# A change to a kernel

A Trainium2 kernel in raw Bass. Each change is traced through the code before it is run; then its result is given, and at the end why.

## The inputs

From the reference program:

~~~python
D_MODEL = 1024
BATCH = 1
SEQ = 2048
DEPTH = 1
DEC_BATCH = 8
DEC_SEQ = 8
PAST_LEN = 2048
PAGE_SIZE = 128
CONV_DIM = 1024
CONV_WIDTH = 3
N_HEADS = 8
N_KV_HEADS = 2
HEAD_DIM = 128
ATT_DIM = N_HEADS * HEAD_DIM
N_IDX_HEADS = 8
IDX_DIM = 64
TOPK_MAX = 256
Q_BLOCK = 128
EPS = 1e-6
NEG_INF = -1e30
kernel_name = "gated_conv_dsa_parallel_hybrid_step"
_drawn_inputs = setup_inputs
def setup_inputs(seed: int = 0) -> dict:
    key = jax.random.key(seed)
    ks = jax.random.split(key, 24)
    f32 = jnp.float32
    n_pages = PAST_LEN // PAGE_SIZE
    n_used = DEC_BATCH * n_pages
    n_phys = n_used + max(1, n_used // 4)
    p_cols = int(sum(_proj_sizes()))
    page_table = jax.random.permutation(ks[0], n_phys)[:n_used].reshape(DEC_BATCH, n_pages).astype(jnp.int32)
    nrm = lambda k, shape, s: jax.random.normal(k, shape, f32) * s
    return {
        "x_prompt": nrm(ks[1], (BATCH, SEQ, D_MODEL), 1.0),
        "x_sample": nrm(ks[2], (DEC_BATCH, DEC_SEQ, D_MODEL), 1.0),
        "c_prompt": nrm(ks[3], (BATCH, D_MODEL), 1.0),
        "c_sample": nrm(ks[4], (DEC_BATCH, D_MODEL), 1.0),
        "cache_k": nrm(ks[5], (DEPTH, n_phys, PAGE_SIZE, N_KV_HEADS, HEAD_DIM), 1.0),
        "cache_v": nrm(ks[6], (DEPTH, n_phys, PAGE_SIZE, N_KV_HEADS, HEAD_DIM), 1.0),
        "cache_kidx": nrm(ks[7], (DEPTH, n_phys, PAGE_SIZE, IDX_DIM), 1.0),
        "state_conv": nrm(ks[8], (DEPTH, DEC_BATCH, CONV_WIDTH - 1, CONV_DIM), 1.0),
        "page_table": page_table,
        "norm_g": 1.0 + nrm(ks[9], (DEPTH, D_MODEL), 0.05),
        "w_mod": nrm(ks[10], (DEPTH, D_MODEL, 3 * D_MODEL), 0.5 * D_MODEL ** -0.5),
        "b_mod": nrm(ks[11], (DEPTH, 3 * D_MODEL), 0.02),
        "w_in": nrm(ks[12], (DEPTH, D_MODEL, p_cols), D_MODEL ** -0.5),
        "conv_w": nrm(ks[13], (DEPTH, CONV_WIDTH, CONV_DIM), CONV_WIDTH ** -0.5),
        "q_norm": 1.0 + nrm(ks[14], (DEPTH, HEAD_DIM), 0.05),
        "k_norm": 1.0 + nrm(ks[15], (DEPTH, HEAD_DIM), 0.05),
        "w_proj_a": nrm(ks[16], (DEPTH, CONV_DIM, D_MODEL), CONV_DIM ** -0.5),
        "w_proj_b": nrm(ks[17], (DEPTH, ATT_DIM, D_MODEL), ATT_DIM ** -0.5),
        "w_out": nrm(ks[18], (DEPTH, D_MODEL, D_MODEL), D_MODEL ** -0.5),
    }
def setup_inputs(seed=0):
    import zlib
    import numpy as np
    out = dict(_drawn_inputs(seed))
    spreads = {}
    factors = {'cache_k': 6.474, 'cache_v': 5.188, 'cache_kidx': 5.534, 'q_norm': 8.0}
    for name, (base, spread) in spreads.items():
        noise = np.random.default_rng([zlib.crc32(name.encode()), seed]).standard_normal(out[name].shape)
        drawn = base * np.exp(spread * noise) if base else spread * noise
        out[name] = __import__('jax').numpy.asarray(drawn.astype(out[name].dtype))
    for name, factor in factors.items():
        out[name] = (out[name] * factor).astype(out[name].dtype)
    return out
~~~

## The kernel

This version passes the check below. Parts that the changes do not touch are left out, as marked.

~~~python
from contextlib import ExitStack
import numpy as np
import concourse.bass as bass
from concourse import mybir
F32, F32R = mybir.dt.float32, mybir.dt.float32r
BF16, F16 = mybir.dt.bfloat16, mybir.dt.float16
U32, I32 = mybir.dt.uint32, mybir.dt.int32
ALU = mybir.AluOpType
ACT = mybir.ActivationFunctionType
AX_X = mybir.AxisListType.X
P = 128
D = 1024
SEQ = 2048
# ... lines 14 to 16 left out
PAST = NPAGES * PAGE
RUN = PAST // P
PER_PAGE = PAGE // RUN
HEADS, KV, HD = 8, 2, 128
IH, ID = 8, 64
TOPK = 256
EPS = 1e-6
NEG = -1e30
TILE = 512
TILES = SEQ // TILE
BLOCKS = TILE // P
# ... lines 28 to 42 left out
PROJ_B = [(n, f) for f in range(KC) for n in ("uh", "uc", "ub", "za")] \
# ... lines 44 to 56 left out
    def mark(self, *event):
        self.n += self.by
        self.values[event] = self.n
        return self.sem, self.by
# ... lines 61 to 63 left out
    def at(self, *event):
        return self.sem, self.values[event] if self.known else 1
    def end(self):
        return self.sem, max(self.values.values(), default=1)
def program(nc, ins, outs, plan):
# ... lines 69 to 78 left out
        at = cursor[0]
# ... lines 80 to 82 left out
    def at(name, shape, dt, offset):
        return nc.alloc_sbuf_tensor_at(name, shape, dt, offset=offset)
    def own(name, shape, dt=F32):
# ... lines 86 to 91 left out
    KIH = at("KIH", [P, SEQ], F32R, rKH)
    KIL = at("KIL", [P, SEQ], F32R, rKL)
    HTH = at("HTH", [P, KC, TILE], F32R, rH)
    HTL = at("HTL", [P, KC, TILE], F32R, rH + 16384)
    LP = at("LP", [P, 2, 2, SEQ], F32, rH)
    BBH = at("BBH", [P, KC, TILE], F32R, rH)
    BBL = at("BBL", [P, KC, TILE], F32R, rH + 16384)
# ... lines 99 to 108 left out
    BAH = at("BAH", [P, KC, TILE], F32R, rB)
    BAL = at("BAL", [P, KC, TILE], F32R, rB + 16384)
# ... lines 111 to 119 left out
    MGH = at("MGH", [P, KC, TILE], F32R, rS)
    MGL = at("MGL", [P, KC, TILE], F32R, rS + 16384)
# ... lines 122 to 124 left out
    T = [at(f"T{i}", [P, TILE], F32, rT + 2048 * i) for i in range(5)]
# ... lines 126 to 129 left out
    JUNK = at("JUNK", [P, PAST + NS], BF16, rJ)
    RB = [at(f"RB{i}", [P, 256], F32, rJ + 1024 * i) for i in range(2)]
    DG = [at(f"DG{i}", [P, 256], F32, rJ + 2048 + 1024 * i) for i in range(2)]
    GT = own("GT", [P, TILE], F16)
    BD = own("BD", [P, TILE], F16)
# ... lines 135 to 142 left out
    PFX = own("PFX", [P, TILE])
# ... lines 144 to 148 left out
    LO, HI, MID, CNT, NEED, ABS = (small(24 + 6 * i, 5) for i in range(6))
    PM = small(60, 16).rearrange("p (u h c) -> p u h c", u=2, h=2)
    NM = small(76, 4).rearrange("p (u h) -> p u h", u=2)
    SUM = small(80, 4).rearrange("p (u h) -> p u h", u=2)
# ... lines 153 to 216 left out
    biased, conv_t, conv_store, constants_v, xs_mod = (
        signal(n) for n in ("biased", "conv_t", "conv_store", "constants_v", "xs_mod"))
# ... lines 219 to 224 left out
    by_slot = lambda row: row.rearrange("t (q i) -> t i q", i=RUN)
    SAMPLE_ITEMS = NSEQ * 4 // 2
    sample_groups = lambda i: [divmod(n, 4) for n in (2 * i, 2 * i + 1)] if 0 <= i < SAMPLE_ITEMS else []
    AFTER_PAGES = range(len(PROJ_A) + len(PROJ_B), len(PROJ_A) + len(PROJ_B) + 3)
# ... lines 229 to 240 left out
    dve_step, pool_step, act_step = signal("dve_step"), signal("pool_step"), signal("act_step")
# ... lines 242 to 250 left out
    idx_done, relu, scored, causal, mask = (signal(n) for n in ("idx_done", "relu", "scored", "causal", "mask"))
# ... lines 252 to 267 left out
    q_scratch = nc.dram_tensor("q_scratch", [TILES, P, HEADS, TILE], F32).ap()
    gb_scratch = nc.dram_tensor("gb_scratch", [TILES, KC, P, TILE], F32).ap()
    ma_scratch = nc.dram_tensor("ma_scratch", [TILES, KC, P, TILE], F32).ap()
    def width(i):
        return (i + 1) * P
    def pieces(w):
        return [(c, min(TILE, w - c)) for c in range(0, w, TILE)]
# ... lines 275 to 282 left out
    UNITS = [(b, pr) for b in range(BLOCKS) for pr in range(HEADS // 2)]
    PT_USES = [(t, u, c) for t in range(TILES) for u, (b, pr) in enumerate(UNITS) for c in range((BLOCKS * t + b + 2) // 2)]
    PT_NUMBER = {use: n for n, use in enumerate(PT_USES)}
    p_use = lambda *use: PT_NUMBER[use]
    p_slot = lambda *use: PT_NUMBER[use] % 3
    on_act = lambda c: c < ACT_COPIES
    p_copied = lambda t, u, c: (p_copy_a if on_act(c) else p_copy).at(t, u, c)
    def p_free(engine, t, u, c):
        before = p_use(t, u, c) - 3
# ... lines 292 to 297 stand in the diff
    last_part = lambda t: parts(t)[-1]
    block = ctx.enter_context(nc.Block())
    @block.sync
    def _(sp):
        def load_w(j):
            if j >= len(GEMMS):
# ... lines 304 to 319 left out
        def row(name):
            a = ins[name]
            return a.rearrange("a (k p) -> (a k) p", p=P)
        for a, n, src in ((0, 8, row("norm_g")), (8, 24, row("b_mod")),
# ... lines 324 to 341 left out
        def store_a(t, i):
# ... lines 343 to 352 left out
            if n == "v":
                sp.wait_ge(*a_done.at(t, i, "P"))
                sp.dma_start(outs["v_prompt"][0, 0, r, f].rearrange("(b p) d -> p b d", p=P),
                             V[:, BLOCKS * t:BLOCKS * (t + 1), f * HD:(f + 1) * HD]).then_inc(*v_out.mark(t, f))
# ... lines 357 to 386 left out
        for t in range(TILES):
            first = t * (len(GEMMS) // TILES)
# ... lines 389 to 416 left out
            sp.wait_ge(*(k_whole.at(t) if t + 1 < TILES else qk.at(t, len(UNITS) - 1)))
# ... lines 418 to 457 left out
    def _(act):
        def link(ins_):
            ins_.then_inc(*act_step.mark(act_step.n))
            act.wait_ge(act_step.sem, act_step.n)
        def split_high(j):
            if j < len(GEMMS):
                act.wait_ge(*w_in_[j % 3].at(j))
                act.activation(WH[j % 3][:, :, :], WR[j % 3][:, :, :], ACT.Copy).then_inc(*w_high.mark(j))
        act.wait_ge(*rows_in.at("all"))
        act.activation(C9[:, :], C9[:, :], ACT.Silu).then_inc(*silu_c.mark())
        def norm(t):
# ... lines 469 to 472 left out
            act.activation(JUNK[:, 0:D], XN[:, b, :], ACT.Square, accum_out=SS[:, b:b + 1]).then_inc(*sumsq.mark(t, "P"))
            if t == 0:
                act.wait_ge(*sumsq.at(t, "P"))
                act.activation(JUNK[0:NS, 0:D], sXN[:, :], ACT.Square, accum_out=NEED[0:NS, 0:1]).then_inc(*sumsq.mark(t, "S"))
# ... lines 477 to 480 left out
        def modulate(t):
            if t == 0:
                act.wait_ge(*mod_ready.at("AM"))
            for k in range(KC):
# ... lines 485 to 489 left out
                act.activation(T[3 + k % 2][:, :], ps[bank("x_t", t, k)][:, :], ACT.Identity,
                               bias=MOD[:, k, 0:1], scale=AM[:, k, 0:1]).then_inc(*x_mod.mark(t, k))
# ... lines 492 to 496 left out
        def evac_a(t, i, j):
            parts_out(t, j)
            n, f = PROJ_A[i]
            for p in parts(t):
# ... lines 501 to 516 left out
                else:
                    act.activation(dst, src, ACT.Copy).then_inc(*evac.mark(j, p))
# ... lines 519 to 531 left out
        def index_relu(t):
            act.wait_ge(*a_done.at(t, len(PROJ_A) - 1, last_part(t)))
            for b in index_blocks(t):
                for h in range(IH):
                    for c, n in pieces(width(BLOCKS * t + b)):
# ... lines 537 to 543 left out
        def conv_taps(f):
            for p in parts(t):
                act.wait_ge(*u_ready.at(t, f, p))
                for w in (2, 1, 0):
# ... lines 548 to 554 left out
                    ins_ = act.activation(dst, src, ACT.Copy, scale=COL[:, 32 + 8 * w + f:33 + 8 * w + f])
                ins_.then_inc(*taps.mark(t, f, p))
        def branch_high(f):
            for p in parts(t):
# ... lines 559 to 565 left out
                if p == "P":
                    act.activation(BAH[:, f, :], T[0][:, :], ACT.Copy).then_inc(*ba_high.mark(t, f, p))
                else:
                    act.activation(sBAH[:, f, :], sT[0][:, :], ACT.Copy).then_inc(*ba_high.mark(t, f, p))
        def evac_b(t, i, j):
            parts_out(t, j)
            n, f = PROJ_B[i]
            for p in parts(t):
# ... lines 574 to 577 left out
                func = ACT.Copy
# ... lines 579 to 605 left out
        def duplicate(s):
            if s < NSEQ:
# ... lines 608 to 610 left out
                act.activation(sKX[s % 2][:, :, :].rearrange("p i (c d) -> p i c d", c=2),
                               sKR[s % 2][:, :, :].unsqueeze(2).to_broadcast([P, RUN, 2, ID]), ACT.Copy).then_inc(*kx_dup.mark(s))
        def sample_keys(i):
            if i % 2 == 0 and i < SAMPLE_ITEMS:
                duplicate(i // 2 + 1)
            for s, c in sample_groups(i):
# ... lines 617 to 620 left out
                act.activation(sKPH[n % 2][:, :], ps[bank("kx", s, c)][:, :], ACT.Copy).then_inc(*kx_high.mark(s, c))
        def sample_scores_out():
            for c in range(5):
                act.wait_ge(*s_score_t.at(c))
                src = ps[bank("sst", c)][0:NS, :]
                if c < 4:
                    ins_ = act.activation(by_slot(sSC[:, 0:PAST])[:, 4 * c:4 * c + 4, :], src.rearrange("t (i q) -> t i q", i=4), ACT.Copy)
# ... lines 628 to 638 stand in the diff
        def sample_attention():
            for u in PAIRS:
                for c in range(5):
                    n = TILE if c < 4 else NS
                    act.wait_ge(*s_bx.at(u, c))
                    if u:
                        act.wait_ge(*s_logits.at(u - 1))
                    act.activation(sBX[:, c * TILE:c * TILE + n], ps[c][:, 0:n], ACT.Copy).then_inc(*s_bx_copy.mark(u, c))
                for m, (e, kv, c) in enumerate(KEY_GROUPS):
# ... lines 648 to 652 left out
                    act.activation(sKPT[:, c * TILE:(c + 1) * TILE], ps[5 + m % 2][:, :], ACT.Copy).then_inc(*s_kt_copy.mark(u, m))
                act.wait_ge(*s_logits.at(u))
                act.activation(sL[:, :], sL[:, :], ACT.Exp, bias=NM[:, 0, 0:1], accum_out=SUM[:, 0, 0:1]).then_inc(*s_exp.mark(u))
                for c in range(5):
                    act.wait_ge(*s_pt.at(u, c))
                    if c < 4:
                        ins_ = act.activation(sPT[:, 4 * c:4 * c + 4, :], ps[5 + c % 2][:, :].rearrange("p (a b) -> p a b", a=4), ACT.Copy)
                    else:
                        ins_ = act.activation(sPTN[:, :], ps[5][0:NS, 0:P], ACT.Copy)
                    ins_.then_inc(*s_pt_copy.mark(u, c))
                act.wait_ge(*s_rb.at(u))
                act.activation(RB[0][:, 0:P], ps[7][:, P:2 * P], ACT.Copy).then_inc(*rb_copy.mark("S", u))
        def key_high(t, f):
# ... lines 666 to 668 left out
            act.activation(KHIGH[:, kv, cols], KT[:, kv, cols], ACT.Copy).then_inc(*k_high.mark(t, f))
        def query_high(t, u):
            act.wait_ge(*q_in[u % 2].at(t, u))
            act.activation(QHIGH[u % 2][:, :, :], QU[u % 2][:, :, :], ACT.Copy).then_inc(*q_high.mark(t, u))
        def attend(t):
            for u in range(len(UNITS) + 1):
                if u < len(UNITS):
                    w = width(BLOCKS * t + UNITS[u][0])
                    for hh in range(2):
                        act.wait_ge(*row_max.at(t, u, hh))
                        row = LP[:, u % 2, hh, 0:w]
                        ins_ = act.activation(row, row, ACT.Exp, bias=NM[:, u % 2, hh:hh + 1],
                                              accum_out=SUM[:, u % 2, hh:hh + 1])
                        ins_.then_inc(*expd.mark(t, u, hh))
                if u >= 1:
# ... lines 684 to 687 left out
                    act.activation(RB[v % 2][:, :], ps[6 + v % 2][:, 256:512], ACT.Copy).then_inc(*rb_copy.mark(t, v))
                if u + 2 < len(UNITS):
                    query_high(t, u + 2)
                if t == 0 and u in (4, 5):
                    split_high(AFTER_PAGES[u - 4])
                if u < len(UNITS):
                    n = BLOCKS * t + UNITS[u][0] + 1
                    for c in range((n + 1) // 2):
                        if on_act(c):
                            act.wait_ge(*p_t.at(t, u, c))
                            if u == 0 and c == 0:
                                act.wait_ge(*ma_out[0].at(t, KC - 2))
                                act.wait_ge(*ma_out[1].at(t, KC - 1))
                            p_free(act, t, u, c)
# ... lines 702 to 707 stand in the diff
                act.wait_ge(*(attn_z.at(t, UNITS[-1]) if p == "P" else s_attn_z.at()))
            for k in range(KC):
                act.activation(BBH[:, k, :], BB[:, k, :], ACT.Copy).then_inc(*bb_high.mark(t, k, "P"))
                if t == 0:
                    act.activation(sBBH[:, k, :], sBB[:, k, :], ACT.Copy).then_inc(*bb_high.mark(t, k, "S"))
        def evac_c(t, n, f, j):
            parts_out(t, j)
            for p in parts(t):
# ... lines 716 to 718 left out
                if n == "pb":
                    if f >= 2:
                        act.wait_ge(*mg_ready.at(t, f - 2, p))
                    act.activation((T if p == "P" else sT)[3 + f % 2][:, :], src, ACT.Copy).then_inc(*evac.mark(j, p))
                elif p == "P":
                    if f >= 2:
                        act.wait_ge(*y_t.at(t, f - 2, p))
                    act.activation(T[1 + f % 2][:, :], src, ACT.Copy, scale=MOD[:, 16 + f, 0:1]).then_inc(*evac.mark(j, p))
                else:
                    if f >= 2:
                        act.wait_ge(*y_t.at(t, f - 2, p))
                    act.activation(sYT[f % 2][:, :], src, ACT.Copy).then_inc(*evac.mark(j, p))
# ... lines 731 to 734 left out
        for t in range(TILES):
            j = len(GEMMS) // TILES * t
            for i in range(len(PROJ_A)):
                split_high(j + 2)
                evac_a(t, i, j)
                if i:
                    root_a(t, i - 1)
                j += 1
            root_a(t, len(PROJ_A) - 1)
            index_relu(t)
# ... lines 745 to 750 stand in the diff
                evac_b(t, i, j)
                if n == "ub":
                    conv_taps(f)
                if n == "uh" and f:
                    branch_high(f - 1)
                if n == "za" and f == KC - 1:
                    branch_high(f)
                for quarter in key_quarters(n, f):
                    key_high(t, quarter)
                if t == 0:
                    sample_keys(i)
# ... lines 762 to 770 stand in the diff
                query_high(t, 0)
                query_high(t, 1)
            attend(t)
            attn_high(t)
            for f in range(KC):
                split_high(j + 2)
                evac_c(t, "pb", f, j)
                if f == 4 and t + 1 < TILES:
                    norm(t + 1)
                j += 1
            if t + 1 < TILES:
# ... lines 782 to 786 left out
            if t == 0:
                act.wait_ge(*conv_t.at("S"))
                for h in range(2):
                    ins_ = act.activation(sCO[:, h * TILE:(h + 1) * TILE], ps[bank("conv", "S", h)][0:2 * NSEQ, :], ACT.Copy)
                ins_.then_inc(*conv_store.mark("S"))
        act.wait_ge(*conv_t.at("P"))
        for h in range(2):
            ins_ = act.activation(CO[:, h * TILE:(h + 1) * TILE], ps[bank("conv", "P", h)][0:2, :], ACT.Copy)
        ins_.then_inc(*conv_store.mark("P"))
    @block.tensor
    def _(pe):
# ... lines 798 to 810 left out
        def turn(out, in_):
            n = in_.shape[0]
# ... lines 813 to 816 left out
        turn(ps[4][:, 0:58], ROWS[:, :]).then_inc(*prep_t.mark("rows"))
# ... lines 818 to 844 left out
        freed[4] = prep_c.at("rows")
# ... lines 846 to 848 left out
        def turn_x(t):
            pe.wait_ge(*xnorm.at(t, last_part(t)))
            for k in range(KC):
                b = aux("x_t", t, k)
                for blk in range(BLOCKS):
# ... lines 854 to 862 left out
        def products(j):
# ... lines 864 to 876 left out
            hi, lo = {"pa": (BAH, BAL), "pb": (BBH, BBL), "wo": (MGH, MGL)}.get(n, (HTH, HTL))
# ... lines 878 to 897 left out
        def after_a(t, i, j):
            n, f = PROJ_A[i]
            for p in parts(t):
                m, blocks = (TILE, BLOCKS) if p == "P" else (NS, 1)
                src = (AS if p == "P" else sAS)[:, i % 8, :]
                rows = m // blocks
# ... lines 904 to 932 left out
        def turn_keys(t, i):
# ... lines 934 to 936 left out
            for p in parts(t):
                pe.wait_ge(*kt_ready.at(t, f, p))
                b = aux("kT", t, f, p)
                blocks, rows = (BLOCKS, P) if p == "P" else (1, NS)
# ... lines 941 to 995 left out
        def sample_attention():
            for u in PAIRS:
                for c in range(5):
                    n = TILE if c < 4 else NS
                    pe.wait_ge(*biased.at(0, "S"))
                    claim(c)
                    rows = by_slot(sSC[:, 0:PAST])[:, 4 * c:4 * c + 4, :] if c < 4 else sSC[:, PAST:PAST + NS]
                    mm(ps[c][:, 0:n], sSEL[u // 2][:, u % 2, :], rows).then_inc(*s_bx.mark(u, c))
# ... lines 1004 to 1170 left out
    def _(dve):
        def link(ins_):
            ins_.then_inc(*dve_step.mark(dve_step.n))
            dve.wait_ge(dve_step.sem, dve_step.n)
        dve.wait_ge(*prep_t.at("rows"))
        link(dve.tensor_copy(COL[:, :], ps[4][:, 0:58]))
        dve.tensor_scalar(COL[:, 56:57], COL[:, 56:57], float(HD) ** -0.5, None, ALU.mult).then_inc(*prep_c.mark("rows"))
# ... lines 1178 to 1197 left out
        def norm(t):
            for p in parts(t):
# ... lines 1200 to 1205 left out
                dve.tensor_scalar(v, s, 1.0 / D, EPS, ALU.mult, ALU.add).then_inc(*var.mark(t, p))
# ... lines 1207 to 1225 left out
        def modulate(t):
            for k in range(KC):
                dve.wait_ge(*x_mod.at(t, k))
                if t and k == 0:
                    dve.wait_ge(*product.at(len(GEMMS) // TILES * t - KC - 1, last_part(t - 1)))
                dve.tensor_copy(HTH[:, k, :], T[3 + k % 2][:, :]).then_inc(*h_high.mark(t, k, "P"))
            if t == 0:
# ... lines 1233 to 1237 left out
                dve.tensor_tensor(tmp, tmp, bc(MOD[:, 0:8, :]), ALU.add).then_inc(*xs_mod.mark())
                dve.wait_ge(*xs_mod.at())
                dve.tensor_copy(sHTH[:, :, :], T[0][:, :].rearrange("p (k t) -> p k t", k=KC)).then_inc(*h_high.mark(t, "S"))
        def item_a(t, i, j):
            n, f = PROJ_A[i]
            for p in parts(t):
                prompt = p == "P"
                m, blocks = (TILE, BLOCKS) if prompt else (NS, 1)
                rows = m // blocks
                src = (AS if prompt else sAS)[:, i % 8, :]
                if n == "ki":
                    dve.wait_ge(*evac.at(j, p))
                    hi, lo = (KIH, KIL) if prompt else (sKIH, sKIL)
# ... lines 1251 to 1301 left out
                elif n == "v":
                    dve.wait_ge(*aux_done.at(t, i, p))
                    b = bank("aux", t, i, p)
                    if prompt:
                        ins_ = dve.tensor_copy(V[:, BLOCKS * t:BLOCKS * (t + 1), f * HD:(f + 1) * HD],
                                               ps[b][:, :].rearrange("p (b d) -> p b d", b=BLOCKS))
# ... lines 1308 to 1310 left out
                else:
                    dve.wait_ge(*evac.at(j, p))
                    hi = (T[1] if prompt else sT[1])[:, 0:m]
# ... lines 1314 to 1316 left out
                    link(dve.tensor_copy(hi.bitcast(F32R), src))
                    for e in range(2):
                        half = slice(e * ID, (e + 1) * ID)
                        dve.tensor_copy(q[0:ID, 2 * f + e, :], src[half])
                        ins_ = dve.tensor_tensor(q[ID:2 * ID, 2 * f + e, :], src[half], hi[half], ALU.subtract)
                    ins_.then_inc(*a_done.mark(t, i, p))
        relus = [0]
        def weigh(t):
            for blk in index_blocks(t):
                runs = pieces(width(BLOCKS * t + blk))
                for h in range(IH):
                    for c, n in runs:
# ... lines 1329 to 1331 left out
                        dst = scores(t)[:, blk, c:c + n]
                        x = T[1 + r % 4][:, 0:n]
                        w = WI[:, blk, h:h + 1]
                        if h == 0:
                            dve.tensor_scalar(dst, x, w, None, ALU.mult).then_inc(*scored.mark(r))
                        else:
                            dve.wait_ge(*scored.at(r - len(runs)))
                            dve.scalar_tensor_tensor(dst, x, w, dst, ALU.mult, ALU.add).then_inc(*scored.mark(r))
        def sample_index():
            def weigh_pages(s, c):
                n = 4 * s + c
                dve.wait_ge(*s_idx.at(s, c))
                rl = PFX[:, 4 * NS * (n % 2):4 * NS * (n % 2 + 1)]
                link(dve.scalar_tensor_tensor(
                    rl.rearrange("p (g x) -> p g x", g=4), ps[bank("sidx", s, c)][:, 0:4 * NS].rearrange("p (g x) -> p g x", g=4), 0.0,
                    sWR[:, s, :, :].rearrange("p h t -> p (h t)").unsqueeze(1).to_broadcast([P, 4, NS]), ALU.max, ALU.mult))
                dve.tensor_reduce(sST[:, 4 * c:4 * c + 4, s * NNEW:(s + 1) * NNEW],
                                  rl.rearrange("p (g h t) -> p g t h", g=4, h=IH), AX_X, ALU.add).then_inc(*s_sum.mark(s, c))
            for s in range(NSEQ):
                for c in range(4):
                    n = 4 * s + c
                    dve.wait_ge(*kx_high.at(s, c))
                    dve.tensor_tensor(sKPL[n % 2][:, :], ps[bank("kx", s, c)][:, :], sKPH[n % 2][:, :].bitcast(F32), ALU.subtract
# ... lines 1355 to 1361 left out
            link(dve.tensor_scalar(PFX[:, :], ps[bank("snew")][:, :], 0.0, None, ALU.max))
            link(dve.tensor_tensor(v4(PFX[:, :]), v4(PFX[:, :]), sWR[:, :, :, :].rearrange("p s h t -> p h s t"), ALU.mult))
            dve.tensor_reduce(sST[0:NS, NPAGES, :], PFX[0:NS, :].rearrange("p (h t) -> p t h", h=IH), AX_X, ALU.add
                              ).then_inc(*s_sum.mark("new"))
        def select(t):
            rows = [(scores(t)[:, b, 0:width(BLOCKS * t + b)], P, b, b) for b in index_blocks(t)]
            if t == 0:
                rows.append((sSC[:, :], NS, 4, "S"))
            k = len(rows)
            c0 = rows[0][2]
            cs = slice(c0, rows[-1][2] + 1)
            if t == 0:
                link(dve.memset(ABS[:, :], 1.0))
                link(dve.memset(CNT[:, :], 0.0))
                dve.wait_ge(*s_bx_copy.at("sc", 4))
            dve.wait_ge(*scored.at(relus[0] - 1))
            for row, n, c, name in rows:
                ins_ = dve.tensor_reduce(ABS[0:n, c:c + 1], row, AX_X, ALU.max, apply_absolute_value=True)
# ... lines 1380 to 1382 left out
            link(dve.tensor_scalar(HI[:, cs], ABS[:, cs], 1.0 + 2.0 ** -20, 1e-25, ALU.mult, ALU.add))
            link(dve.tensor_scalar(LO[:, cs], HI[:, cs], -1.0, None, ALU.mult))
            link(dve.memset(MID[:, cs], 0.0))
            dve.wait_ge(*causal.at(t))
            for step in range(STEPS):
                for row, n, c, name in rows:
                    link(dve.tensor_scalar(JUNK[0:n, 0:row.shape[1]], row, MID[0:n, c:c + 1], 0.0, ALU.is_ge, ALU.add,
                                           accum_out=CNT[0:n, c:c + 1]))
                dve.tensor_scalar(GE[:, cs], CNT[:, cs], float(TOPK), None, ALU.is_ge)
                link(dve.tensor_scalar(LT[:, cs], CNT[:, cs], float(TOPK), None, ALU.is_lt))
                dve.copy_predicated(LO[:, cs], GE[:, cs], MID[:, cs])
                link(dve.copy_predicated(HI[:, cs], LT[:, cs], MID[:, cs]))
# ... lines 1395 to 1413 stand in the diff
                dve.wait_ge(*s_qk.at(u, "new"))
                if u:
                    dve.wait_ge(*s_pt.at(u - 1, 4))
                for c in range(5):
                    n = TILE if c < 4 else NS
                    ins_ = dve.tensor_tensor_reduce(sL[:, c * TILE:c * TILE + n], ps[c][:, 0:n], sBX[:, c * TILE:c * TILE + n],
                                                    1.0, -3e38, ALU.add, ALU.max, LO[:, c:c + 1])
                link(ins_)
                dve.tensor_reduce(NM[:, 0, 0:1], LO[:, 0:5], AX_X, ALU.max, negate=True).then_inc(*s_logits.mark(u))
# ... lines 1423 to 1426 left out
                dve.tensor_scalar(DG[0][:, 0:P], ident[:, :], RIN[:, 0, 0:1], None, ALU.mult).then_inc(*s_dg.mark(u))
                dve.wait_ge(*rb_copy.at("S", u))
                for kv in range(KV):
                    rows = lambda ap: ap.rearrange("p (s k g t) -> p s k g t", s=2, k=KV, g=4)[:, :, kv]
                    ins_ = dve.tensor_tensor(
                        sBB[:, 4 * kv:4 * kv + 4, 2 * u * NNEW:2 * (u + 1) * NNEW].rearrange("p g (s t) -> p s g t", s=2),
                        rows(ps[7][:, 0:P]), rows(RB[0][:, 0:P]), ALU.mult)
                ins_.then_inc(*s_attn.mark(u))
        def mask_logits(t, u):
            blk, pr = UNITS[u]
            runs = pieces(width(BLOCKS * t + blk))
            if u >= 2:
                dve.wait_ge(*pv.at(t, u - 2))
            if pr == 0:
                dve.wait_ge(*(biased if blk in index_blocks(t) else causal).at(t, blk))
            for hh in range(2):
                for x, (c, n) in enumerate(runs):
                    dve.wait_ge(*qk.at(t, u, hh, c))
                    ins_ = dve.tensor_tensor_reduce(LP[:, u % 2, hh, c:c + n], ps[bank("qk", t, u, hh, c)][:, 0:n],
                                                    scores(t)[:, blk, c:c + n], 1.0, -3e38, ALU.add, ALU.max,
                                                    PM[:, u % 2, hh, x:x + 1])
                    ins_.then_inc(*logits.mark(t, u, hh, c))
                dve.wait_ge(*logits.at(t, u, hh, runs[-1][0]))
                dve.tensor_reduce(NM[:, u % 2, hh:hh + 1], PM[:, u % 2, hh, 0:len(runs)], AX_X, ALU.max, negate=True
                                  ).then_inc(*row_max.mark(t, u, hh))
        def finish(t, u):
            blk, pr = UNITS[u]
            dve.wait_ge(*rb_copy.at(t, u))
            dve.tensor_tensor(BB[:, 2 * pr:2 * pr + 2, blk * P:(blk + 1) * P],
                              ps[6 + u % 2][:, 0:256].rearrange("p (h q) -> p h q", h=2),
                              RB[u % 2][:, :].rearrange("p (h q) -> p h q", h=2), ALU.mult).then_inc(*attn.mark(t, u))
        def attend(t):
            dve.wait_ge(*gate_mul.at(t, KC - 1, "P"))
            dve.wait_ge(*product.at(len(GEMMS) // TILES * t + len(PROJ_A) + len(PROJ_B) - 1, last_part(t)))
            mask_logits(t, 0)
            for u in range(len(UNITS)):
# ... lines 1463 to 1468 left out
                for hh in range(2):
                    ins_ = dve.tensor_scalar(DG[u % 2][:, hh * P:(hh + 1) * P], ident[:, :], RIN[:, u % 2, hh:hh + 1], None, ALU.mult)
                ins_.then_inc(*diag.mark(t, u))
                n = BLOCKS * t + UNITS[u][0] + 1
                for c in range((n + 1) // 2):
                    if on_act(c):
                        continue
                    dve.wait_ge(*p_t.at(t, u, c))
                    p_free(dve, t, u, c)
                    m = 256 * min(2, n - 2 * c)
# ... lines 1479 to 1484 stand in the diff
                x = (T if p == "P" else sT)[3 + f % 2][:, :]
                gate = (GB if p == "P" else sGB)[:, f, :]
                dve.wait_ge(*evac.at(j, p))
                if p == "P":
                    dve.wait_ge(*gb_in[f % 2].at(t, f))
                link(dve.tensor_tensor(x, x, gate, ALU.mult))
                if p == "P":
                    dve.wait_ge(*ma_in[f % 2].at(t, f))
                link(dve.tensor_tensor(x, x, T[1 + f % 2][:, :] if p == "P" else sMA[:, f, :], ALU.add))
                dve.tensor_copy((MGH if p == "P" else sMGH)[:, f, :], x).then_inc(*merged.mark(t, f, p))
        def residual(t, f):
            for p in parts(t):
                dve.wait_ge(*y_t.at(t, f, p))
                b = bank("y", t, f, p)
                if p == "P":
# ... lines 1500 to 1502 left out
                    dve.tensor_tensor(YO[f % 2][:, :, :].rearrange("p b d -> p (b d)"), ps[b][:, :],
                                      XR[f % 2][:, :, :].rearrange("p b d -> p (b d)"), ALU.add).then_inc(*y_sum.mark(t, f, p))
                else:
                    dve.wait_ge(*xs_in.at())
                    dve.tensor_tensor(sYO[:, f * P:(f + 1) * P], ps[b][0:NS, 0:P], sXR[:, f * P:(f + 1) * P], ALU.add
                                      ).then_inc(*y_sum.mark(t, f, p))
        def gate_sample(f, j):
            dve.wait_ge(*evac.at(j, "S"))
            dve.tensor_tensor(s3(sYT[f % 2][:, :]), s3(sYT[f % 2][:, :]),
                              MOD[:, 16 + f, 1:9].unsqueeze(2).to_broadcast([P, NSEQ, NNEW]), ALU.mult).then_inc(*gated.mark(f))
# ... lines 1513 to 1526 left out
        dve.tensor_tensor(MOD[:, 16:24, :], ps[3][:, 144:216].rearrange("p (f c) -> p f c", c=9),
                          COL[:, 24:32].unsqueeze(2).to_broadcast([P, 8, 9]), ALU.add).then_inc(*mod_ready.mark("gate"))
        for t in range(TILES):
            j = len(GEMMS) // TILES * t
# ... lines 1531 to 1540 left out
            j += len(PROJ_B)
            for f in range(KC):
                merge(t, f, j)
                if f == 4 and t + 1 < TILES:
                    norm(t + 1)
                j += 1
            if t + 1 < TILES:
# ... lines 1548 to 1556 left out
    def _(pool):
        def link(ins_):
            ins_.then_inc(*pool_step.mark(pool_step.n))
            pool.wait_ge(pool_step.sem, pool_step.n)
# ... lines 1561 to 1566 left out
        def split_low(j):
            if j < len(GEMMS):
                pool.wait_ge(*w_high.at(j))
                pool.tensor_tensor(WL[j % 3][:, :, :], WR[j % 3][:, :, :], WH[j % 3][:, :, :].bitcast(F32), ALU.subtract
                                   ).then_inc(*w_split.mark(j))
        def gather(out, cache, s, sig):
            rows = cache.rearrange("n (c r) d -> (n c) (r d)", c=PER_PAGE)
            pool.indirect_dma_start(out, None, rows, bass.IndirectOffsetOnAxis(ap=ROW[:, s:s + 1], axis=0)).then_inc(*sig)
# ... lines 1575 to 1590 left out
        def h_low(t):
# ... lines 1592 to 1595 left out
            if t == 0:
                pool.wait_ge(*h_high.at(t, "S"))
                pool.tensor_tensor(sHTL[:, :, :], T[0][:, :].rearrange("p (k t) -> p k t", k=KC),
                                   sHTH[:, :, :].bitcast(F32), ALU.subtract).then_inc(*h_ready.mark(t, "S"))
        def fill_future(t):
            for b in range(BLOCKS):
                i = BLOCKS * t + b
                row = scores(t)[:, b, 0:width(i)]
# ... lines 1604 to 1607 left out
                pool.affine_select(out=row[:, i * P:], in_=row[:, i * P:], compare_op=ALU.is_ge, fill=NEG, base=0,
                                   pattern=[[-1, P]], channel_multiplier=1).then_inc(*causal.mark(t, b))
            if t == 0:
                pool.wait_ge(dve_step.sem, abs_values[t, "S"] if known else 1)
                new = sSC[:, PAST:PAST + NS]
                v = new.rearrange("p (s t) -> p s t", s=NSEQ)
                link(pool.affine_select(out=new, in_=new, compare_op=ALU.is_ge, fill=NEG, base=0, pattern=[[-1, NS]],
                                        channel_multiplier=1))
                pool.affine_select(out=v, in_=v, compare_op=ALU.is_ge, fill=NEG, base=NNEW - 1, pattern=[[NNEW, NSEQ], [0, NNEW]],
                                   channel_multiplier=-1).then_inc(*causal.mark(t, "S"))
            causal.values[t,] = causal.n
        def conv_input(f, j):
            for p in parts(t):
# ... lines 1621 to 1623 left out
                if p == "P":
                    pool.tensor_copy(U[:, 0:2], HALO[:, f, :])
                    link(pool.tensor_tensor(U[:, 2:TILE + 2], T[2][:, :], T[1][:, :], ALU.mult))
                    pool.tensor_copy(HALO[:, f, :], U[:, TILE:TILE + 2]).then_inc(*u_ready.mark(t, f, p))
                else:
                    pool.tensor_copy(sU[:, :, 0:2], sHS[:, f, :, :])
                    link(pool.tensor_tensor(sU[:, :, 2:NNEW + 2], s3(sT[2][:, :]), s3(sT[1][:, :]), ALU.mult))
                    pool.tensor_copy(sUK[:, f, :, :], sU[:, :, NNEW:NNEW + 2]).then_inc(*u_ready.mark(t, f, p))
        def convolve(f, j):
            for p in parts(t):
                x = [a[:, :] for a in (T if p == "P" else sT)]
                pool.wait_ge(*taps.at(t, f, p))
                link(pool.tensor_tensor(x[0], x[0], x[2], ALU.add))
                link(pool.tensor_tensor(x[0], x[0], x[1], ALU.add))
                link(pool.tensor_tensor(x[0], x[0], x[3], ALU.mult))
                pool.wait_ge(*evac.at(j, p))
                pool.tensor_tensor(x[0], x[0], x[4], ALU.mult).then_inc(*conv.mark(t, f, p))
        def branch_low(f):
            for p in parts(t):
                pool.wait_ge(*ba_high.at(t, f, p))
                if p == "P":
                    pool.tensor_tensor(BAL[:, f, :], T[0][:, :], BAH[:, f, :].bitcast(F32), ALU.subtract).then_inc(*ba_ready.mark(t, f, p))
                else:
                    pool.tensor_tensor(sBAL[:, f, :], sT[0][:, :], sBAH[:, f, :].bitcast(F32), ALU.subtract
                                       ).then_inc(*ba_ready.mark(t, f, p))
        def gate_a(f, j):
            for p in parts(t):
# ... lines 1651 to 1653 left out
                pool.tensor_tensor(x if p == "P" else sMA[:, f, :], x, g, ALU.mult).then_inc(*gate_mul.mark(t, f, p))
        def key_low(t, f):
            kv, cols = key_quarter(t, f)
            pool.wait_ge(*k_high.at(t, f))
            pool.tensor_tensor(KLOW[:, kv, cols], KT[:, kv, cols], KHIGH[:, kv, cols].bitcast(F32), ALU.subtract
                               ).then_inc(*k_split.mark(t, f))
        def whole_keys(t):
            pool.wait_ge(*qk.at(t, len(UNITS) - 1))
            for f in range(KC):
                kv, cols = key_quarter(t, f)
                ins_ = pool.tensor_tensor(KT[:, kv, cols], KLOW[:, kv, cols].bitcast(F32), KHIGH[:, kv, cols].bitcast(F32), ALU.add)
            ins_.then_inc(*k_whole.mark(t))
        def query_low(t, u):
            pool.wait_ge(*q_high.at(t, u))
            pool.tensor_tensor(QLOW[u % 2][:, :, :], QU[u % 2][:, :, :], QHIGH[u % 2][:, :, :].bitcast(F32), ALU.subtract
                               ).then_inc(*q_split.mark(t, u))
        def attn_gate(t, u):
# ... lines 1671 to 1673 left out
            pool.tensor_tensor(x, x, SZB[:, 2 * pr:2 * pr + 2, blk * P:(blk + 1) * P], ALU.mult).then_inc(*attn_z.mark(t, UNITS[u]))
        def attn_low(t):
            for k in range(KC):
                pool.wait_ge(*bb_high.at(t, k, "P"))
                pool.tensor_tensor(BBL[:, k, :], BB[:, k, :], BBH[:, k, :].bitcast(F32), ALU.subtract).then_inc(*bb_ready.mark(t, k, "P"))
                if t == 0:
                    pool.wait_ge(*bb_high.at(t, k, "S"))
                    pool.tensor_tensor(sBBL[:, k, :], sBB[:, k, :], sBBH[:, k, :].bitcast(F32), ALU.subtract
                                       ).then_inc(*bb_ready.mark(t, k, "S"))
        def merge_low(t, f):
            for p in parts(t):
                pool.wait_ge(*merged.at(t, f, p))
                x = (T if p == "P" else sT)[3 + f % 2][:, :]
                hi, lo = (MGH, MGL) if p == "P" else (sMGH, sMGL)
                pool.tensor_tensor(lo[:, f, :], x, hi[:, f, :].bitcast(F32), ALU.subtract).then_inc(*mg_ready.mark(t, f, p))
# ... lines 1689 to 1692 left out
        h_low(0)
        gather_index_keys(0)
        gather_index_keys(1)
        for t in range(TILES):
            j = len(GEMMS) // TILES * t
            for i in range(len(PROJ_A)):
# ... lines 1699 to 1704 stand in the diff
                    gather_index_keys(i // 2 + 2)
                if i == (SAMPLE_ITEMS + 3 if t == 0 else 1):
                    fill_future(t)
                n, f = PROJ_B[i]
                if n == "uc":
                    conv_input(f, j)
# ... lines 1711 to 1715 left out
                    branch_low(f)
                if n == "pa":
                    gate_a(f, j)
                for quarter in key_quarters(n, f):
                    key_low(t, quarter)
                j += 1
# ... lines 1722 to 1730 stand in the diff
                if u + 2 < len(UNITS):
                    query_low(t, u + 2)
                if t == 0 and u in (4, 5):
                    split_low(AFTER_PAGES[u - 4])
                if u:
                    attn_gate(t, u - 1)
                if u == len(UNITS) - 2 and t + 1 < TILES:
# ... lines 1738 to 1744 left out
            if t + 1 < TILES:
# ... lines 1746 to 1756 left out
def declare(nc, arrays):
    ins = {n: nc.dram_tensor("in_" + n, a.shape, mybir.dt.from_np(a.dtype), kind="ExternalInput").ap() for n, a in arrays.items()}
    outs = {n: nc.dram_tensor("out_" + n, shape, F32, kind="ExternalOutput").ap() for n, shape in _OUTS}
# ... lines 1760 to 1771 left out
~~~

## The check

Each version is built for the chip and then run in the instruction-level simulator with its race detector on. The run must end, and the outputs must be finite and agree with the reference within bounds. A version can fail by a data race, a semaphore race, a deadlock, NaN or inf, wrong values, a read of memory that it has not written, or a refusal by the build. The simulator fills memory that was never written with NaN and refuses most reads of bytes that still belong to an earlier tile.

## Change 1, to the kernel above

~~~diff
--- before.py
+++ after.py
@@ -292,6 +292,9 @@
         if before >= 0 and PT_USES[before][0] == t:
             engine.wait_ge(*pv.at(*PT_USES[before]))
     scores = lambda t: SC0 if t == 0 else SC
+    late_blocks = lambda t: range(1, BLOCKS) if t == TILES - 1 else ()
+    late_runs = lambda t, u: [(b, r) for b in late_blocks(t) for r, unit in enumerate((4 * b - 4, 4 * b - 3, 4 * b - 2, 4 * b - 2))
+                              if unit == u]
     index_blocks = lambda t: [b for b in range(BLOCKS) if width(BLOCKS * t + b) > TOPK]
     NORMED = [i for i, (n, f) in enumerate(PROJ_A) if n in ("k", "q")]
     s3 = lambda ap: ap.rearrange("p (s t) -> p s t", s=NSEQ)
@@ -628,11 +631,14 @@
                 else:
                     ins_ = act.activation(sSC[:, PAST:PAST + NS], src[:, 0:NS], ACT.Copy)
                 ins_.then_inc(*s_bx_copy.mark("sc", c))
+        def block_mask(t, b):
+            act.wait_ge(*mask.at(t, b))
+            row = scores(t)[:, b, 0:width(BLOCKS * t + b)]
+            act.activation(row, row, ACT.Copy, scale=-NEG).then_inc(*biased.mark(t, b))
         def masks(t):
             for b in index_blocks(t):
-                act.wait_ge(*mask.at(t, b))
-                row = scores(t)[:, b, 0:width(BLOCKS * t + b)]
-                act.activation(row, row, ACT.Copy, scale=-NEG).then_inc(*biased.mark(t, b))
+                if b not in late_blocks(t):
+                    block_mask(t, b)
             if t == 0:
                 act.wait_ge(*mask.at(t, "S"))
                 act.activation(sSC[:, :], sSC[:, :], ACT.Copy, scale=-NEG).then_inc(*biased.mark(t, "S"))
@@ -702,6 +708,9 @@
                             m = 256 * min(2, n - 2 * c)
                             act.activation(T[p_slot(t, u, c)][:, 0:m], ps[bank("tr", t, u, c)][:, 0:m], ACT.Copy
                                            ).then_inc(*p_copy_a.mark(t, u, c))
+                for b, r in late_runs(t, u):
+                    if r == len(pieces(width(BLOCKS * t + b))) - 1:
+                        block_mask(t, b)
         def attn_high(t):
             act.wait_ge(*pv.at(t, len(UNITS) - 1))
             for p in parts(t):
@@ -745,6 +754,9 @@
             if t == 0:
                 duplicate(0)
             for i in range(len(PROJ_B)):
+                if t and i == len(PROJ_B) - 1:
+                    query_high(t, 0)
+                    query_high(t, 1)
                 if j + 2 not in AFTER_PAGES:
                     split_high(j + 2)
                 n, f = PROJ_B[i]
@@ -762,9 +774,6 @@
                     if i == SAMPLE_ITEMS + 2:
                         sample_scores_out()
                 j += 1
-            if t:
-                query_high(t, 0)
-                query_high(t, 1)
             masks(t)
             if t == 0:
                 sample_attention()
@@ -1395,19 +1404,30 @@
                 link(dve.tensor_tensor(MID[:, cs], LO[:, cs], HI[:, cs], ALU.add))
                 link(dve.tensor_scalar(MID[:, cs], MID[:, cs], 0.5, None, ALU.mult))
             for row, n, c, name in rows:
-                hi, lo, need = HI[0:n, c:c + 1], LO[0:n, c:c + 1], NEED[0:n, c:c + 1]
-                link(dve.tensor_scalar(JUNK[0:n, 0:row.shape[1]], row, hi, 0.0, ALU.is_ge, ALU.add, accum_out=CNT[0:n, c:c + 1]))
-                link(dve.tensor_scalar(need, CNT[0:n, c:c + 1], -1.0, float(TOPK), ALU.mult, ALU.add))
-                for a, m in pieces(row.shape[1]):
-                    x, g, band, pre = row[:, a:a + m], GT[0:n, 0:m], BD[0:n, 0:m], PFX[0:n, 0:m]
-                    if a:
-                        link(dve.tensor_copy(CNT[0:n, c:c + 1], PFX[0:n, TILE - 1:TILE]))
-                    link(dve.tensor_scalar(g, x, hi, None, ALU.is_ge))
-                    link(dve.scalar_tensor_tensor(band, x, lo, g, ALU.is_ge, ALU.subtract))
-                    link(dve.tensor_tensor_scan(pre, band, band, CNT[0:n, c:c + 1] if a else 0.0, ALU.add, ALU.bypass))
-                    link(dve.scalar_tensor_tensor(band, pre, need, band, ALU.is_le, ALU.mult))
-                    ins_ = dve.scalar_tensor_tensor(x, band, -1.0, g, ALU.add, ALU.add)
+                link(dve.tensor_scalar(JUNK[0:n, 0:row.shape[1]], row, HI[0:n, c:c + 1], 0.0, ALU.is_ge, ALU.add,
+                                       accum_out=CNT[0:n, c:c + 1]))
+                link(dve.tensor_scalar(NEED[0:n, c:c + 1], CNT[0:n, c:c + 1], -1.0, float(TOPK), ALU.mult, ALU.add))
+            for row, n, c, name in rows:
+                if name not in late_blocks(t):
+                    for r in range(len(pieces(row.shape[1]))):
+                        choose(t, row, n, c, name, r)
+        def choose(t, row, n, c, name, r):
+            hi, lo, need = HI[0:n, c:c + 1], LO[0:n, c:c + 1], NEED[0:n, c:c + 1]
+            runs = pieces(row.shape[1])
+            a, m = runs[r]
+            x, g, band, pre = row[:, a:a + m], GT[0:n, 0:m], BD[0:n, 0:m], PFX[0:n, 0:m]
+            link(dve.tensor_scalar(g, x, hi, None, ALU.is_ge))
+            link(dve.scalar_tensor_tensor(band, x, lo, g, ALU.is_ge, ALU.subtract))
+            link(dve.tensor_tensor_scan(pre, band, band, CNT[0:n, c:c + 1] if a else 0.0, ALU.add, ALU.bypass))
+            if r + 1 < len(runs):
+                link(dve.tensor_copy(CNT[0:n, c:c + 1], PFX[0:n, TILE - 1:TILE]))
+            link(dve.scalar_tensor_tensor(band, pre, need, band, ALU.is_le, ALU.mult))
+            ins_ = dve.scalar_tensor_tensor(x, band, -1.0, g, ALU.add, ALU.add)
+            if r + 1 < len(runs):
+                link(ins_)
+            else:
                 ins_.then_inc(*mask.mark(t, name))
+                dve.wait_ge(*mask.at(t, name))
         def sample_attention():
             for u in PAIRS:
                 dve.wait_ge(*s_bx_copy.at(u, 4))
@@ -1479,6 +1499,8 @@
                     dve.tensor_copy(T[p_slot(t, u, c)][:, 0:m], ps[bank("tr", t, u, c)][:, 0:m]).then_inc(*p_copy.mark(t, u, c))
                 if u:
                     finish(t, u - 1)
+                for b, r in late_runs(t, u):
+                    choose(t, scores(t)[:, b, 0:width(BLOCKS * t + b)], P, b, b, r)
             finish(t, len(UNITS) - 1)
         def merge(t, f, j):
             for p in parts(t):
@@ -1699,6 +1721,9 @@
                 split_low(j + 2)
                 j += 1
             for i in range(len(PROJ_B)):
+                if t and i == len(PROJ_B) - 1:
+                    query_low(t, 0)
+                    query_low(t, 1)
                 if j + 2 not in AFTER_PAGES:
                     split_low(j + 2)
                 if t == 0 and i % 2 and i // 2 + 2 < NSEQ:
@@ -1722,9 +1747,9 @@
             if t == 0:
                 for n in range(len(PAGE_USES)):
                     gather_pages(n)
-            query_low(t, 0)
-            query_low(t, 1)
-            if t == 0:
+            if t == 0:
+                query_low(t, 0)
+                query_low(t, 1)
                 pool.wait_ge(*s_attn.at(PAIRS[-1]))
                 pool.tensor_tensor(sBB[:, :, :], sBB[:, :, :], sSZB[:, :, :], ALU.mult).then_inc(*s_attn_z.mark())
             for u in range(len(UNITS)):
~~~

### Trace

1. Hunks in diff order.
   - Lambdas: `late_blocks` is blocks 1 to 3 at `t == TILES - 1` only. `late_runs` maps (block, run) to a unit.
   - ACT `block_mask` is split out of `masks`, which skips late blocks. It reads and writes rows of `scores(t)`, waits `mask` and increments `biased`.
   - ACT `attend` calls `block_mask` at the end of the unit that holds a block's last run.
   - ACT `query_high(t, 0/1)` moves for t > 0 to before the last PROJ_B item. It touches `QU`, `QHIGH`, `q_in` and `q_high`.
   - DVE `select` splits its tail: counts for all rows first, then `choose` for each run of the non-late rows. It touches HI, LO, NEED, CNT, GT, BD, PFX and JUNK.
   - DVE `attend` calls `choose` for late runs after `finish(t, u - 1)`.
   - Pool `query_low(t, 0/1)` moves likewise for t > 0; at t = 0 it stays.

2. Run counts. TILE is 512 and BLOCKS is 4, so TILES is 4 and the late tile is t = 3. Widths are 14·128 = 1792 for block 1, 1920 for block 2 and 2048 for block 3. `pieces` gives (512, 512, 512, 256), (512, 512, 512, 384) and four of 512, so four runs each. The tuple `(4*b-4, 4*b-3, 4*b-2, 4*b-2)` also has four entries: block 1 gets units 0, 1, 2, 2; block 2 gets 4, 5, 6, 6; block 3 gets 8, 9, 10, 10. Every run is chosen once, in order. On ACT `r == 3` holds at units 2, 6 and 10, one `block_mask` per block. At ACT's extra trip u = 16 nothing matches.

3. Is the mask ready before block 1's logits? UNITS has four pairs per block, so block 1 begins at unit 4. `mask_logits` waits there: `if pr == 0: dve.wait_ge(*(biased ...).at(t, blk))`. The call site is in the left-out lines 1463 to 1468; one unit ahead would put it in DVE trip 3. DVE signals `mask` for block 1 at the end of trip 2 and ACT signals `biased` at the end of its own trip 2. Even a one-unit prefetch therefore follows the mark in program order.

4. Can ACT and DVE wait on each other around trip 2? DVE reaches `choose` after `finish(t, 1)`, which waits `rb_copy` of unit 1. ACT issues that copy in trip 2 under `if u >= 1`, before its `block_mask`. ACT's other trip 2 waits include `row_max` of unit 2, which precedes the choices on DVE, `p_t` from PE, and `q_in` through `query_high(t, 4)`. None needs block 1's `biased`. DVE's next need of `biased` comes after ACT has its `mask`. The same spacing repeats at units 6 and 8, and 10 and 12. No cycle shows here.

5. Semaphore numbering. `mark` adds to `n` in code order. For t = 3 DVE marks `mask` for block 0 in `select`, then 1, 2, 3. ACT marks `biased` for 0 in `masks`, then 1, 2, 3. Each has one incrementing engine and ascending order, so a wait for block 1 cannot be met by block 2's mark.

6. Does the carry survive a run's interval? The scan of run 0 starts at 0.0, and the linked `tensor_copy(CNT[0:n, c:c + 1], PFX[0:n, TILE - 1:TILE])` stores its last prefix. Run 1 then scans from CNT. The copy sits after the linked scan and before PFX can be rewritten. Other blocks use other columns of CNT. Non-final runs are 512 wide, so `TILE - 1` is written each time. The printed `attend` code writes SUM, NM, PM, RIN and DG but not CNT, NEED, HI or LO. `sample_attention` writes LO, but only for the t = 0 samples; `norm` writes NEED only at t = 0. The values match the old order of copying at the next run's start.

7. Count pass. Every row now counts into CNT, then NEED is derived under `link`, before any `choose` overwrites CNT. JUNK shares its base with RB and DG (`rJ`); could a late choice overwrite RB or DG? `choose` never names JUNK, and both JUNK passes stay linked inside `select`, ahead of `attend`. That closes it.

8. Hazards among DVE instructions. The Trainium skill warns that same-engine read-after-write on VectorE needs a semaphore. In `choose` each instruction but the last is linked; in the last run the mark is followed by `dve.wait_ge(*mask.at(t, name))`. So GT, BD and PFX are free before the next choice, and all earlier runs have landed before ACT reads the row. Operands are the old ones, legal in SBUF.

9. Late reads of the score rows. Could a row change between `select` and unit 10? SC was already read by `mask_logits` for all blocks through `attend`, so it had to live. `choose` writes only its own block's row, whose logits start later; `fill_future` was waited by `causal.at(t)` inside `select`. The non-late block 0 is masked by `masks(t)` as before.

10. Moved queries. For t = 1, 2, 3 ACT waits `q_in[u % 2].at(t, u)` before `evac_b` of the last item. Could that load depend on the last item's output? The sync engine's load order is in left-out lines 389 to 416, so this cannot be decided on the page. Q is produced in PROJ_A and goes through `q_scratch`, so the data itself does not need the last PROJ_B product.

11. Order of the moved pair. Pool's `query_low` waits `q_high`, which ACT now marks at the matching place before `split_high(j + 2)`; Pool's `split_low(j + 2)` follows it, so neither queue waits on a later entry of the other. The last product's own weights were split two items earlier. At t = 0 both engines keep the old position. The placements of `QU`, `QHIGH` and `QLOW` are left out; whether they share bytes with an operand of the last product cannot be told. The queries are still marked in the order (t, 0), (t, 1), then `u + 2`.

12. Weighing. The late selection holds in index, carry and order on the printed lines. The riskiest new access is the in-place `choose` on a later block while attention runs; `dve.wait_ge(*(biased ...).at(t, blk))` together with ACT's `mask` wait closes it. What remains is the moved `query_high`, where a hidden load order could hang or a hidden overlap could race; no printed line shows either. The forecast is a pass, with that reserve.

Verdict before the run: it passes the check (chance of passing: 70 in 100).

### Result

The version passed the check.

## Why change 1 passed

A near version failed with a data race:

~~~text
RaceCondition: Single-core race (core 0)
WRITE(GT_114) without proper synchronization with prior op READ(GT_114) which is DVE instruction #553, but this WRITE is only synchronized with DVE instructions through #552.
Prior Instruction I-26966 : DVE TensorScalarPtr wait:S[dve_step]>=307 out=[dt.float32@SC0_169_set+1024:[[2048, 128], [1, 384]]] in=[dt.float16@BD_115_set:[[512, 128], [1, 384]], -1, dt.float16@GT_114_set:[[512, 128], [1, 384]]] op0=AluOpType.add reverse0=False op1=AluOpType.add reverse1=False apply_transpose=False is_tensor_scalar_addr=False is_scalar_tensor_tensor=True is_tensor_tensor_scan=False negate_second_output=False  update:S[mask]++1
[cut]
~~~

From that version to this one:

~~~diff
--- before.py
+++ after.py
@@ -1428,4 +1428,5 @@
             else:
                 ins_.then_inc(*mask.mark(t, name))
+                dve.wait_ge(*mask.at(t, name))
         def sample_attention():
             for u in PAIRS:
~~~

The weak spot is the boundary between two blocks in `select`. The last instruction of a block's last run reads `BD` and `GT` and increments `mask`, not `dve_step`. The next block's `choose` opens by writing `GT` with `link(dve.tensor_scalar(g, x, hi, None, ALU.is_ge))`. In this version `dve.wait_ge(*mask.at(t, name))` stands between them.

The near version lacks only that line. Its message names the prior `READ(GT_114)` as DVE instruction #553, with the write synchronized only through #552. The printed read updates `S[mask]` and writes 384 columns of `SC0` at +1024: block 2 of the first tile. The writing instruction is cut off; likely it is the opening `tensor_scalar` of block 3, which follows block 2 in that tile.

In the earlier passing kernel the next row first ran the `JUNK` count and the `NEED` update, each under `link`. Their `dve_step` waits came after the marked instruction and before the next write of `GT`. Hoisting both into a loop of their own removed that cover. The rule comes from the message: program order on DVE is not enough to order this read and write. The Trainium skill's VectorE warning covers read-after-write. Harm on a chip was not run.

The trace in hindsight. The forecast was right. Two steps slip in detail, and neither slip touches the forecast. Step 6 lists RIN among the writes of the printed `attend` code, but the printed lines only read it. Step 4 leaves the `pv` wait of `p_free` out of ACT's waits in trip 2; that wait is for a use three earlier, of unit 2 at the latest, so it does not need block 1's `biased`. Step 8 decided it: it found the last run's instruction unlinked and quoted the `mask` wait that frees `GT` and `BD`. It did not say that the old count pass used to give this cover, and step 12 ranked the in-place late write as riskier. The recounts hold: widths 1792, 1920 and 2048, four runs each, last runs at units 2, 6 and 10. Steps 3, 10 and 11 touched left-out lines; the pass shows, in the simulator only, that the call site of `mask_logits`, the query load order and the placement of the query buffers caused no fault; it does not show what those lines say.

To carry over. When linked instructions are hoisted out of a loop, check whether their waits also separated one trip's last read of a scratch buffer from the next trip's first write, above all where that last instruction increments another semaphore than the link's.
